# A change to a kernel

A Trainium2 kernel in raw Bass. Each change is traced through the code before it is run; then its result is given, and at the end why.

## The inputs

From the reference program:

~~~python
D_MODEL = 1024
BATCH = 1
SEQ = 512
DEPTH = 1
DEC_BATCH = 1
DEC_SEQ = 1024
PAST_LEN = 128
ATT_HEADS = 4
ATT_QK_DIM = 64
ATT_V_DIM = 2 * ATT_QK_DIM
ATT_WIDTH = ATT_HEADS * ATT_V_DIM
Q_BLOCK = 128
HG_HEADS = 4
HG_K = 128
HG_V = 128
HG_WIDTH = HG_HEADS * HG_V
HG_CHUNK = 64
MIX_WIDTH = ATT_WIDTH + HG_WIDTH
IN_SPLITS = (ATT_HEADS * 2 * ATT_QK_DIM, ATT_HEADS * 2 * ATT_QK_DIM, ATT_WIDTH,
             HG_HEADS * HG_K, HG_HEADS * HG_K, HG_HEADS * HG_K, HG_WIDTH, HG_WIDTH)
IN_WIDTH = sum(IN_SPLITS)
N_EXPERTS = 16
EC_CAPACITY = 2
EXPERT_FF = 1024
EPS = 1e-6
kernel_name = 'hybrid_diffattn_hgrn2_ec_encoder'
_drawn_inputs = setup_inputs
def setup_inputs(seed: int = 0) -> dict:
    key = jax.random.key(seed)
    ks = jax.random.split(key, 20)
    nrm = jax.random.normal
    f32 = jnp.float32
    return {
        'x_prompt': nrm(ks[0], (BATCH, SEQ, D_MODEL), f32),
        'x_sample': nrm(ks[1], (DEC_BATCH, DEC_SEQ, D_MODEL), f32),
        'norm_mix_g': 1.0 + 0.02 * nrm(ks[2], (DEPTH, D_MODEL), f32),
        'w_in': nrm(ks[3], (DEPTH, D_MODEL, IN_WIDTH), f32) * D_MODEL ** -0.5,
        'lambda_q1': 0.1 * nrm(ks[4], (DEPTH, ATT_QK_DIM), f32),
        'lambda_k1': 0.1 * nrm(ks[5], (DEPTH, ATT_QK_DIM), f32),
        'lambda_q2': 0.1 * nrm(ks[6], (DEPTH, ATT_QK_DIM), f32),
        'lambda_k2': 0.1 * nrm(ks[7], (DEPTH, ATT_QK_DIM), f32),
        'diff_subln_g': 1.0 + 0.02 * nrm(ks[8], (DEPTH, ATT_V_DIM), f32),
        'hgrn_lb': 0.5 * nrm(ks[9], (DEPTH, 2, HG_HEADS * HG_K), f32),
        'hgrn_norm_g': 1.0 + 0.02 * nrm(ks[10], (DEPTH, HG_V), f32),
        'w_out': nrm(ks[11], (DEPTH, MIX_WIDTH, D_MODEL), f32) * MIX_WIDTH ** -0.5,
        'norm_ffn_g': 1.0 + 0.02 * nrm(ks[12], (DEPTH, D_MODEL), f32),
        'w_router': nrm(ks[13], (DEPTH, D_MODEL, N_EXPERTS), f32) * D_MODEL ** -0.5,
        'w_gate': nrm(ks[14], (DEPTH, N_EXPERTS, D_MODEL, EXPERT_FF), f32) * D_MODEL ** -0.5,
        'w_up': nrm(ks[15], (DEPTH, N_EXPERTS, D_MODEL, EXPERT_FF), f32) * D_MODEL ** -0.5,
        'w_down': nrm(ks[16], (DEPTH, N_EXPERTS, EXPERT_FF, D_MODEL), f32) * EXPERT_FF ** -0.5,
        'final_norm_g': 1.0 + 0.02 * nrm(ks[17], (D_MODEL,), f32),
    }
def setup_inputs(seed=0):
    import zlib
    import numpy as np
    out = dict(_drawn_inputs(seed))
    spreads = {}
    factors = {'lambda_k1': 3.092,
     'lambda_q2': 3.058,
     'diff_subln_g': 4.29,
     'hgrn_norm_g': 4.728,
     'norm_ffn_g': 4.133,
     'final_norm_g': 2.872}
    for name, (base, spread) in spreads.items():
        noise = np.random.default_rng([zlib.crc32(name.encode()), seed]).standard_normal(out[name].shape)
        drawn = base * np.exp(spread * noise) if base else spread * noise
        out[name] = __import__('jax').numpy.asarray(drawn.astype(out[name].dtype))
    for name, factor in factors.items():
        out[name] = (out[name] * factor).astype(out[name].dtype)
    return out
~~~

## The kernel

This version passes the check below. Parts that the changes do not touch are left out, as marked.

~~~python
import itertools
from contextlib import ExitStack, contextmanager
from dataclasses import dataclass
import numpy as np
import concourse.bass as bass
from concourse import mybir
F32 = mybir.dt.float32
F32R = mybir.dt.float32r
I32 = mybir.dt.int32
U32 = mybir.dt.uint32
ALU = mybir.AluOpType
ACT = mybir.ActivationFunctionType
AX_X = mybir.AxisListType.X
P = 128
D = 1024
DT = D // P
BLK = 512
# ... lines 18 to 20 left out
T_SAMPLE, T_PROMPT = 1024, 512
N_TOK = T_SAMPLE + T_PROMPT
COL_AQ, COL_AK, COL_AV, COL_HQ, COL_HFF, COL_HFB, COL_HI, COL_HG = range(0, 8 * BLK, BLK)
HALF = DT // 2
CUTS = 2
EXPERTS = 16
FF = 1024
FT = FF // P
CAP_SAMPLE, CAP_PROMPT = 2 * T_SAMPLE // EXPERTS, 2 * T_PROMPT // EXPERTS
SLOTS = CAP_PROMPT + CAP_SAMPLE
EPS = 1e-6
LAM_INIT = 0.2
TOP = 8
GROUPS = [0, 96, 64]
# ... lines 35 to 37 left out
BIG = 3.0e38
# ... lines 39 to 44 left out
        half = 1 << (k - 1)
# ... lines 46 to 55 left out
        self.sem, self.end = sem, 0
class Signal:
    def __init__(self, line, per, ahead=True, times=HEADS):
        self.sem, self.per = line.sem, per
        self.fresh = ahead and line.end == 0
        self.start = per if self.fresh else line.end
        line.end = self.start + times * per
    def at(self, i, k):
        return i * self.per + (self.start + k + 1)
# ... lines 65 to 71 left out
        _, signal, k = self.uses[n - 1]
        return signal.sem, signal.at(i if n else i - 1, k)
@contextmanager
def semaphores(nc, prefix):
    made = {}
    def sem(name):
        if name not in made:
            made[name] = Line(nc.alloc_semaphore(f"{prefix}_{name}"))
        return made[name]
    yield sem
    nc.clear_and_free_semaphores([line.sem for line in made.values()])
    nc.all_engine_barrier()
class Carrier:
    def __init__(self, eng, cells, constant):
        self.eng, self.cells, self.constant, self.count = eng, cells, constant[:, 0:1], 0
    def __call__(self, part=slice(None)):
# ... lines 88 to 92 left out
        self.sem, self.shares, self.index = sem, shares, index
        rows = lambda first, end: slice(GROUPS[first], GROUPS[end] + EXPERTS)
        one, two, three, both = rows(0, 0), rows(1, 1), rows(2, 2), rows(2, 1)
        of_s, of_p = CAP_SAMPLE // TOP, CAP_PROMPT // TOP
# ... lines 97 to 99 left out
        last = [(three, table_last[three, :], r * TOP) for r in range(of_p)]
# ... lines 101 to 105 left out
        rows, table, column, what = self.steps[n]
# ... lines 107 to 115 left out
def start_signals(eng, signals):
    for s in signals:
        if s.fresh:
            eng.sem_inc(s.sem, s.start)
def build(nc, x_s, x_p, g_mix, w_in, lq1, lk1, lq2, lk2, subln, lb_cols, hg_norm, w_out, g_ffn,
          w_router, w_gate, w_up, w_down, g_final, masks_in, dist_in, ident_in, out_p, out_s):
    h2_dram = nc.dram_tensor("h2_rows", (N_TOK, D), F32, kind="Internal").ap()
    y_dram = nc.dram_tensor("y_rows", (N_TOK, D), F32, kind="Internal").ap()
    turned_dram = nc.dram_tensor("turned_rows", (D, T_PROMPT), F32, kind="Internal").ap()
    with ExitStack() as whole:
        keep = lambda name, shape, dt=F32: whole.enter_context(nc.sbuf_tensor(name, shape, dt))
        psum = whole.enter_context(nc.psum_tensor("psum", [P, 8 * BLK], F32))
        banks = [psum[:, b * BLK:(b + 1) * BLK] for b in range(8)]
# ... lines 129 to 142 stand in the diff
        self.ins, self.ident, self.minus_half, self.aff, self.shares = ins, ident, minus_half, aff, shares
        self.slope_cols = keep("slope_cols", [P, 2, HEADS])
        self.lb, self.one_minus_lb = keep("lb", [P, 2 * HEADS]), keep("one_minus_lb", [P, 2 * HEADS])
# ... lines 146 to 151 left out
        plain = lambda name: sem(name).sem
# ... lines 153 to 155 left out
    def load_ident(self, sp):
        sp.dma_start(self.ident[:], self.ins["ident"]).then_inc(self.ident_in, 16)
    def loads(self, sp):
        for n, name in enumerate(("lq1", "lk1", "lq2", "lk2")):
            sp.dma_start(self.lam_in[:, n, :], self.ins[name][0].partition_broadcast(P)).then_inc(self.loaded, 16)
        sp.dma_start(self.lb_raw[:], self.ins["lb_cols"]).then_inc(self.loaded, 16)
        sp.dma_start(self.att_g[:], self.ins["subln"].rearrange("o p -> p o")).then_inc(self.loaded, 16)
        sp.dma_start(self.hg_g[:], self.ins["hg_norm"].rearrange("o p -> p o")).then_inc(self.loaded, 16)
# ... lines 164 to 221 left out
def mixer_memory(nc, ctx):
    sb = lambda name, shape, dt=F32: ctx.enter_context(nc.sbuf_tensor(name, shape, dt))
    s, p, o = Memory(), Memory(), Memory()
    T, TP, KB = T_SAMPLE, T_PROMPT, 1024
    v, k_rows = sb("v_rows", [P, T // P, P]), sb("k_rows", [P, T // P, P])
    normed, squares = sb("normed", [P, BC, P]), sb("squares", [P, BLK])
# ... lines 228 to 236 left out
        m.v, m.k_rows, m.normed, m.squares, m.w_hi, m.w_lo, m.small, m.small_n = v, k_rows, normed, squares, w_hi, w_lo, small, small_n
# ... lines 238 to 242 left out
    of_s, of_p, of_o = overlay(nc, ctx, 64 * KB, (
        {"hT_hi": ([P, DT, T], F32R), "hT_lo": ([P, DT, T], F32R)},
        {"hP_hi": ([P, DT, TP], F32R), "hP_lo": ([P, DT, TP], F32R), "hP_raw": ([P, DT, TP], F32), "w_raw_p": ([P, 2, HALF, P], F32)},
        {"wo": ([P, 2, 2, HALF, D], F32R)}))
# ... lines 247 to 251 left out
    of_s, of_p, of_o = overlay(nc, ctx, 32 * KB, (
        {f"{name}{d}": ([P, T], F32) for name in ("q", "k", "f1", "state") for d in range(2)},
        {"mixT_p": ([P, 2 * HEADS, TP], F32), **{f"{name}{d}_p": ([P, TP], F32) for name in ("q", "k", "f1", "state") for d in range(2)}},
        {"mixT_held": ([P, 2 * HEADS, TP], F32), "h2_0": ([P, D], F32), "h2_1": ([P, D], F32), "h2T": ([P, DT, P], F32), "junk_o": ([P, D], F32)}))
    for m, of, end in ((s, of_s, ""), (p, of_p, "_p")):
# ... lines 257 to 260 left out
    o.h2, o.h2T, o.junk = [of_o["h2_0"], of_o["h2_1"]], of_o["h2T"], of_o["junk_o"]
    of_h, of_a, of_p, of_o = overlay(nc, ctx, 24 * KB, (
        {"land3": ([P, T], F32), "land4": ([P, T], F32), "w_raw_s": ([P, 2, HALF, P], F32), "gate": ([P, T], F32),
         "at": ([P, T // P, P], F32), "fup": ([P, 2, BLK], F32)},
        {f"{name}{n}": ([P, T], F32R) for name in ("q_hi", "q_lo", "k_both") for n in range(2)},
        {"gate_p": ([P, TP], F32), "at_p": ([P, TP // P, P], F32), "fup_p": ([P, 2, BLK], F32),
         **{f"{name}{n}_p": ([P, TP], F32R) for name in ("q_hi", "q_lo", "k_both") for n in range(2)}},
# ... lines 268 to 271 left out
    for m, of, end in ((s, of_h, ""), (p, of_p, "_p")):
        m.gate, m.at = of[f"gate{end}"], of[f"at{end}"]
        m.fup = [of[f"fup{end}"][:, d, :] for d in range(2)]
    for m, of, end in ((s, of_a, ""), (p, of_p, "_p")):
# ... lines 276 to 278 left out
    s.g_row, s.junk = (m_state[f"state{d}"] for d in range(2))
    spare = [s.mixT[:, n, :] for n in range(2 * HEADS)]
    p.xt, p.h, p.g_row, p.junk = spare[0:4], spare[4:6], s.g_row, s.junk
    p.turned = [tile.rearrange("p (n c) -> p n c", c=P) for tile in spare[6:8]]
    o.raw = [land[:, n, :] for n in range(3)]
    o.x1, o.xr, o.g_row, o.merging = [of_o["x1_0"], of_o["x1_1"]], [of_o["xr_0"], of_o["xr_1"]], of_o["g_row_o"], of_o["merging"]
    o.mixT = [s.mixT[:, :, t * P:(t + 1) * P] for t in range(T // P)] + [p.mixT[:, :, t * P:(t + 1) * P] for t in range(TP // P)]
    return s, p, o
def normalise(sem, g, T, x, g_mix, consts, tiles, mem, before=None, turned_dram=None):
    NT = T // P
    signal = lambda name, per: Signal(sem(f"n_{name}"), per, ahead=False, times=1)
    x_in = [signal(f"x_in{g}_{t}", 16) for t in range(NT)]
    g_in = before.signals["g_in"] if before else signal("g_in", 16)
    stored = [sem(f"n_stored{s}").sem for s in range(2)]
    squared, powed, scaled, summed = (signal(name, NT) for name in ("squared", "powed", "scaled", "summed"))
    turned, hi_done, lo_done = (signal(name, 2 * NT) for name in ("turned", "hi_done", "lo_done"))
    ss, ms, rstd = (mem.small_n[:, n, :] for n in range(3))
# ... lines 296 to 298 left out
    def load(sp, t):
        sp.dma_start(mem.xt[t][:], x[t * P:(t + 1) * P, :]).then_inc(x_in[t].sem, 16)
# ... lines 301 to 303 left out
        def body(step):
            kind, t = step
            if kind == "turn":
                if g == 0 and t == 0:
                    pe.wait_ge(consts.ident_in, 16)
                pe.wait_ge(scaled.sem, scaled.at(0, t))
                for b in range(2):
                    if t >= len(tiles):
                        read = hi_done if before else lo_done
                        pe.wait_ge(read.sem, read.at(0, 2 * (t - len(tiles)) + b))
                    elif before:
                        pe.wait_ge(before.signals["lo_done"].sem, before.signals["lo_done"].last(0))
                    for n in range(4):
                        mm = pe.transpose(bank(t, b)[:, n * P:(n + 1) * P],
                                          mem.h[t % H][:, (4 * b + n) * P:(4 * b + n + 1) * P], consts.ident[:])
                    mm.then_inc(turned.sem, 1)
# ... lines 320 to 364 left out
        def body(step):
            kind, t = step
            if kind == "square":
                pool.wait_ge(summed.sem, summed.at(0, t))
                pool.tensor_tensor(rstd[:, t:t + 1], ms[:, t:t + 1], consts.minus_half[:, 0:1], ALU.pow).then_inc(powed.sem, 1)
# ... lines 370 to 375 left out
    of = lambda tile, q: tile[:, 2 * q:2 * q + 2, :]
    def loads(sp):
        sp.wait_ge(before.proj.summed.sem, before.proj.summed.last(HEADS - 1))
        for q in range(QUARTERS):
            sp.dma_start(of(mem.hT_raw, q), of(turned_dram.rearrange("(n p) c -> p n c", p=P), q)).then_inc(loaded[q], 16)
    def scalar(act):
        def body(step):
            q = step[1]
            act.wait_ge(loaded[q], 16)
            act.copy(of(mem.hT_hi, q), of(mem.hT_raw, q)).then_inc(hi_done.sem, 1)
        return body
    def vector(dve):
        def body(step):
            q = step[1]
            dve.wait_ge(hi_done.sem, hi_done.at(0, q))
            dve.tensor_tensor(of(mem.hT_lo, q), of(mem.hT_raw, q), of(mem.hT_hi, q).bitcast(F32),
                              ALU.subtract).then_inc(lo_done.sem, 1)
        return body
    nothing = lambda eng: lambda step: None
# ... lines 395 to 397 left out
    def __init__(self, sem, T, cols, ring, by_dve, banks, w_in, mem, before=None, rows=None):
        self.cols, self.ring, self.mem, self.banks, self.before, self.rows = cols, ring, mem, banks, before, rows
# ... lines 400 to 422 left out
    def load(self, sp, j, column, u):
        part = self.w[:, (u % 2) * HALF:(u % 2 + 1) * HALF, self.cols[u // 2]:self.cols[u // 2] + BLK]
        src = part[:, :, 0:P] if column is None else part[:, :, P:][:, :, bass.ds(column, P)]
        if self.before and column is None and u < self.ring:
            if u < self.before.ring:
                last = self.before.units - self.before.ring + u
                sp.wait_ge(self.before.lo.sem, self.before.lo.at(HEADS - 1, last))
            else:
                sp.wait_ge(self.before.summed.sem, self.before.summed.last(HEADS - 1))
        sp.wait_ge(self.lo.sem, self.lo.at(j, u - self.ring))
        sp.dma_start(self.mem.w_raw[u % self.ring], src).then_inc(self.raw_in[u % self.ring].sem, 16)
# ... lines 434 to 446 left out
        tile, half = divmod(u, 2)
# ... lines 448 to 467 left out
        u, b, part = n // (CUTS * self.NB), n // CUTS % self.NB, n % CUTS
# ... lines 469 to 474 left out
def beside(slots, proj, lead=0):
    pieces = CUTS * proj.units * proj.NB
    out, done, passed = [("split", 0)], 0, 0
    counted = lambda step: step[0] not in ("squares", "mean")
    total = sum(map(counted, slots))
    for step in slots:
        out.append(step)
        passed += counted(step)
        upto = lead + (pieces - lead) * passed // total
        for n in range(done, upto):
            out += proj.piece(n)
        done = upto
    return out
def beside_at(slots, proj):
    out = [("split", 0)]
    for step in slots:
# ... lines 491 to 499 left out
    for step in host:
# ... lines 501 to 518 left out
    sem = ctx.enter_context(semaphores(nc, "m"))
# ... lines 520 to 540 left out
    for n, step in enumerate(s for s in h_p.stages[2] if s[0] in ("k_rows", "state")):
# ... lines 542 to 544 left out
    crossing, late = [], 2
    for step in a_s.stages[3]:
# ... lines 547 to 555 left out
    begun = 2 * CUTS * h_s.proj.NB
# ... lines 557 to 561 left out
    for step in a_p.stages[3]:
# ... lines 563 to 571 left out
        for step in turning(T_SAMPLE // P, 2):
            n[0](step)
        made(eng)
        for kind, step in opening:
# ... lines 576 to 597 left out
        for kind, step in ending:
# ... lines 599 to 602 left out
        for step in o_tiles:
# ... lines 604 to 606 left out
        def _(sp):
            load, load_g = n_s.loads
            load(sp, 0)
            load(sp, 1)
            consts.load_ident(sp)
            load_g(sp)
            for t in range(2, T_SAMPLE // P):
                load(sp, t)
            consts.loads(sp)
            load, _ = n_p.loads
            h_s.loads(sp, lambda: [load(sp, t) for t in range(T_PROMPT // P)])
            a_s.loads(sp)
            u_p.loads(sp)
            h_p.loads(sp)
            early, late = o.loads
            a_p.loads(sp, lambda: early(sp))
            late(sp)
        @block.tensor
        def _(pe):
            program(pe, [[k.tensor(pe) for k in pair] for pair in ((n_s, n_p), (h_s, h_p), (a_s, a_p), (u_p,))],
                    o.tensor(pe), consts.tensor)
        @block.scalar
        def _(act):
            program(act, [[k.scalar(act) for k in pair] for pair in ((n_s, n_p), (h_s, h_p), (a_s, a_p), (u_p,))],
                    o.scalar(act), consts.scalar)
        @block.vector
        def _(dve):
            program(dve, [[k.vector(dve) for k in pair] for pair in ((n_s, n_p), (h_s, h_p), (a_s, a_p), (u_p,))],
                    o.vector(dve), consts.vector)
        @block.gpsimd
        def _(pool):
            consts.halves(pool)
            program(pool, [[k.gpsimd(pool) for k in pair] for pair in ((n_s, n_p), (h_s, h_p), (a_s, a_p), (u_p,))],
                    o.gpsimd(pool), consts.gpsimd)
def hgrn(sem, g, T, w_in, masks_in, consts, banks, mem, after, rows):
    plain, sem = sem, lambda name: plain(f"h_{name}")
    NT, NB = T // P, T // BLK
    ident, lb, one_minus_lb, hg_g, carried, minus_half = (
        consts.ident, consts.lb, consts.one_minus_lb, consts.hg_g, consts.carried, consts.minus_half)
    X, FAR, TURN = banks[0:4], banks[4], banks[5]
# ... lines 647 to 659 left out
    squared = Signal(sem("squared"), NB)
# ... lines 661 to 665 left out
    mean = Signal(sem("mean"), NB)
    normed = Signal(sem("normed"), NB)
# ... lines 668 to 672 left out
    powed = Signal(sem("powed"), NB)
# ... lines 674 to 692 left out
        for step in slots:
# ... lines 694 to 710 left out
    ss, ms, rstd = (mem.small[:, n, :] for n in range(8, 11))
# ... lines 712 to 719 left out
        at = BLK - (BLK >> (k - 1))
# ... lines 721 to 724 left out
    def loads(sp, behind_ring=None):
        start_signals(sp, proj.raw_in)
        for u in range(proj.units):
            if u == proj.ring and behind_ring:
                behind_ring()
            proj.load(sp, 0, None, u)
        if after:
            sp.wait_ge(after.signals["biased"].sem, after.signals["biased"].last(HEADS - 1))
        sp.dma_start(mem.masks[:], masks_in).then_inc(mask_in, 16)
        with sp.Fori(0, HEADS - 1) as i:
            column = sp.snap(i * P)
            for u in range(proj.units):
                proj.load(sp, i + 1, column, u)
# ... lines 738 to 1027 left out
def attention(sem, g, T, w_in, dist_in, consts, banks, mem, before):
    plain, sem = sem, lambda name: plain(f"a_{name}")
    NT, NB = T // P, T // BLK
    ident, slope_cols, neg_lam, att_g, carried, minus_half = (
        consts.ident, consts.slope_cols, consts.neg_lam, consts.att_g, consts.carried, consts.minus_half)
# ... lines 1033 to 1045 left out
    squared = Signal(sem("squared"), NB)
# ... lines 1047 to 1052 left out
    normed = Signal(sem("normed"), NB)
    mixed = Signal(sem("mixed"), NB)
    taken = Signal(sem("taken"), 2)
    powed = Signal(sem("powed"), NB)
    last = proj.units * NB
# ... lines 1058 to 1091 left out
    for step in slots:
# ... lines 1093 to 1103 left out
    ss, ms, rstd, inv = small[:, 4, :], small[:, 5, :], small[:, 6, :], small[:, 7, :]
# ... lines 1105 to 1111 left out
    def loads(sp, behind_first=None):
        start_signals(sp, proj.raw_in)
        for u in range(proj.units):
            proj.load(sp, 0, None, u)
        if behind_first:
            behind_first()
        for held in (before.signals["summed_up"], before.signals["placed"]):
            sp.wait_ge(held.sem, held.last(HEADS - 1))
        sp.dma_start(mem.dist[:], dist_in).then_inc(dist_ready, 16)
        with sp.Fori(0, HEADS - 1) as i:
            column = sp.snap(i * P)
            for u in range(proj.units):
                proj.load(sp, i + 1, column, u)
# ... lines 1125 to 1313 left out
        def body(step, i, j):
            kind = step[0]
            if kind == "mean":
                b = step[1]
                pool.wait_ge(scales.sem, scales.at(i, 4 * b + 3))
                pool.wait_ge(normed.sem, normed.at(i, b - 1))
                pool.tensor_tensor(rstd[:, 0:BC], ms[:, 8:8 + BC], minus_half[:, 0:BC], ALU.pow).then_inc(powed.sem, 1)
# ... lines 1321 to 1324 left out
def project_out(sem, xs, w_out, g_ffn, w_router, consts, banks, mem, aff, aff_last, shares, index, index_cols, gate_cols, h2_dram, y_dram, before_h, before):
    NT = N_TOK // P
# ... lines 1327 to 1343 left out
    SUMS, TURNS, LOGITS, TURNED = (banks[6:8], banks[0:2]), banks[2:4], banks[4], banks[5]
# ... lines 1345 to 1399 left out
    def load(sp, n):
        sp.dma_start(mem.raw[slot[n]][:], w_out[0, order[n] * P:(order[n] + 1) * P, :]).then_inc(w_in[slot[n]], 16)
# ... lines 1402 to 1540 left out
        def body(step):
            kind, t = step[0:2]
            if kind == "mean":
                pool.wait_ge(mean, t + 1)
                pool.tensor_tensor(rstd[:, t:t + 1], ms[:, t:t + 1], minus_half[:, 0:1], ALU.pow).then_inc(powed, 1)
            elif kind == "back":
                pool.wait_ge(chosen.sem, chosen.ends[2])
                pool.tensor_copy(back_index[one, :], index[two, 0:P][:, ::-1]).then_inc(backed, 1)
                pool.tensor_copy(index_f[one, :], index[one, 0:P]).then_inc(backed, 1)
                pool.tensor_copy(index_f[three, low], index[three, FIRST]).then_inc(backed, 1)
            elif kind == "split":
                u = t
                pool.wait_ge(m_hi, u + 1)
                pool.tensor_tensor(mem.w_lo[:, u % 2, :, :], mixed_half(u),
                                  mem.w_hi[:, u % 2, :, :].bitcast(F32), ALU.subtract).then_inc(m_lo, 1)
        return body
    def vector(dve):
        def body(step):
# ... lines 1559 to 1600 left out
            elif kind == "merge":
# ... lines 1602 to 1610 left out
                dve.tensor_tensor(later[at], second, first, ALU.is_gt).then_inc(merged, 1)
                dve.scalar_tensor_tensor(apart[at], back_index[at], float(before), index_f[at], ALU.add,
                                         ALU.subtract).then_inc(merged, 1)
                for to in results:
                    dve.tensor_tensor(best[to], first, second, ALU.max).then_inc(merged, 1)
                dve.wait_ge(merged, done + 2)
                dve.tensor_tensor(apart[at], apart[at], later[at], ALU.mult).then_inc(merged, 1)
                done += 3 + len(results)
                dve.wait_ge(merged, done)
                for to in reversed(results):
                    dve.tensor_tensor(index_f[to], index_f[at], apart[at], ALU.add).then_inc(merged, 1)
                dve.wait_ge(columns_turned, t + 1)
                of = slice(0, EXPERTS)
                if t:
                    dve.tensor_scalar(index_cols[:, 0, :], SUMS[t][0][:, of], float(T_SAMPLE), None, ALU.add).then_inc(columns, 1)
# ... lines 1626 to 1636 stand in the diff
        raw = sb("raw", [P, RAW, FF])
        w_hi, w_lo = sb("we_hi", [P, PARTS, FF], F32R), sb("we_lo", [P, PARTS, FF], F32R)
        rows_p, rows_s = sb("rows_p", [P, D]), sb("rows_s", [P, D])
# ... lines 1640 to 1647 left out
        low_rows = sb("low_rows", [CAP_PROMPT, D])
        result_p, result_s = sb("result_p", [CAP_PROMPT, D]), sb("result_s", [P, D])
        carried_act = sb("carried_act", [P, 1])
        carried_pool = sb("carried_pool", [P, 6])
# ... lines 1652 to 1657 stand in the diff
        turned = Signal(sem("turned"), 2 * 4)
        x_hi_made, x_lo_made = Signal(sem("x_hi_made"), 2 * 4), Signal(sem("x_lo_made"), 2 * 4)
        gate_first, up_first = Signal(sem("gate_first"), 2 * 4), Signal(sem("up_first"), 2 * 4)
        gate_sum, silued = Signal(sem("gate_sum"), 2 * 4), Signal(sem("silued"), 2 * 4)
        up_sum, product = Signal(sem("up_sum"), 2 * 4), Signal(sem("product"), 2 * 4)
        hid_hi_made, hid_lo_made = Signal(sem("hid_hi_made"), 2 * 4), Signal(sem("hid_lo_made"), 2 * 4)
        scaled_low, scaled_p, scaled_s = (Signal(sem(s), 2 * 2) for s in ("scaled_low", "scaled_p", "scaled_s"))
        indexed = Signal(sem("indexed"), 4 + 2)
# ... lines 1666 to 1671 stand in the diff
        def pair_of_banks(p, stage, b):
            first = 4 * ((p + {"gate": 0, "up": 1}[stage]) % 2) + 2 * b
            both = psum[:, first * BLK:(first + 2) * BLK].rearrange("p (n c) -> p n c", c=BLK)
# ... lines 1675 to 1681 stand in the diff
            for p in range(2):
                for n in range(UNITS):
                    ahead = n + PARTS - 1
                    if ahead < UNITS:
                        out.append(("split", i, p, ahead))
                    elif not (last and p == 1):
                        out.append(("split", *next_of(i, p), ahead - UNITS))
                    out.append(("unit", i, p, n))
                    if n in after:
# ... lines 1691 to 1697 stand in the diff
            body("turn", 0, 0)
# ... lines 1699 to 1709 stand in the diff
            if p == 0:
                return [(parts[0][:, tiles, :], slice(CAP_PROMPT, TILE)), (parts[1][:, tiles, 0:CAP_PROMPT], slice(0, CAP_PROMPT))]
            return [(parts[1][:, tiles, CAP_PROMPT:SLOTS], slice(2 * CAP_PROMPT, TILE))]
        with nc.Block() as block:
# ... lines 1714 to 1722 stand in the diff
                            if n < 4 * Q:
                                w, h = (w_gate, w_up)[n // Q % 2], n // (2 * Q)
                                at = (n % Q) * 2 * P
                                src = w[0, bass.ds(e, 1), at:at + 2 * P, h * BLK:(h + 1) * BLK].rearrange("e (a p) f -> p (e a) f", p=P)
                                to = raw[:, s, :].rearrange("p (a f) -> p a f", f=BLK)
                            else:
# ... lines 1729 to 1736 stand in the diff
                def body(kind, i, p, n=None):
                    if kind == "turn":
                        pe.wait_ge(gathered.sem, gathered.at(i, 16 * p + 31))
# ... lines 1740 to 1747 left out
                    elif kind == "unit":
                        s = n % PARTS
                        pe.wait_ge(lo.sem, lo.at(i, p * UNITS + n))
                        if n < 4 * Q:
# ... lines 1752 to 1754 left out
                            elif n == Q:
                                pe.wait_ge(scaled_p.sem, scaled_p.at(i, 2 * p - 1))
# ... lines 1757 to 1790 left out
            def _(act):
                start_signals(act, [hi, x_hi_made, gate_first, up_first, silued, hid_hi_made, scaled_low, scaled_s])
                def body(kind, i, p, n=None):
# ... lines 1794 to 1817 left out
                    elif kind == "silu":
                        for e in (4 * p + 2 * n, 4 * p + 2 * n + 1):
                            act.wait_ge(gate_sum.sem, gate_sum.at(i, e))
                            part = silu[:, 2 * (e % 4):2 * (e % 4) + 2, :]
                            act.activation(part, part, ACT.Silu).then_inc(silued.sem, 1)
                    elif kind == "high":
                        act.wait_ge(used.sem, used.at(i, p * UNITS - 1))
                        for e in (4 * p + 2 * n, 4 * p + 2 * n + 1):
                            part = (slice(None), slice(2 * (e % 4), 2 * (e % 4) + 2), slice(None))
# ... lines 1827 to 1830 left out
                    elif kind == "result":
                        act.wait_ge(used.sem, used.at(i, p * UNITS + UNITS - 1))
                        act.wait_ge(written.sem, written.at(i, p - 1))
                        act.copy(carried_act[:], minus_half[:, 0:1])
                        for h in range(2):
                            act.activation(low_rows[:, h * BLK:(h + 1) * BLK], half(p, "down")[h][CAP_PROMPT:P, :], ACT.Copy,
                                           scale=gate_cols[CAP_PROMPT:P, 0, bass.ds(2 * i + p, 1)]).then_inc(scaled_low.sem, 1)
# ... lines 1838 to 1843 stand in the diff
                start_signals(dve, [lo, x_lo_made, gate_sum, up_sum, product, hid_lo_made, scaled_p])
                def body(kind, i, p, n=None):
                    if kind == "split":
                        dve.wait_ge(hi.sem, hi.at(i, p * UNITS + n))
# ... lines 1848 to 1863 left out
                    elif kind == "up":
                        for b in range(2):
# ... lines 1866 to 1869 left out
                            dve.tensor_tensor(part, part, second, ALU.add).then_inc(up_sum.sem, 1)
                        for b in range(2):
                            e = 4 * p + 2 * n + b
                            part = (slice(None), slice(2 * (e % 4), 2 * (e % 4) + 2), slice(None))
                            dve.wait_ge(up_sum.sem, up_sum.at(i, e))
                            dve.wait_ge(silued.sem, silued.at(i, e))
                            dve.tensor_tensor(hid[part], hid[part], silu[part], ALU.mult).then_inc(product.sem, 1)
                    elif kind == "low":
                        for e in (4 * p + 2 * n, 4 * p + 2 * n + 1):
                            part = (slice(None), slice(2 * (e % 4), 2 * (e % 4) + 2), slice(None))
# ... lines 1880 to 1883 left out
                    elif kind == "result":
                        for h in range(2):
                            dve.wait_ge(scaled_low.sem, scaled_low.at(i, 2 * p + h))
# ... lines 1887 to 1892 stand in the diff
                start_signals(pool, [indexed, written])
                carry = Carrier(pool, carried_pool, minus_half)
                def body(kind, i, p, n=None):
                    if kind == "gather":
# ... lines 1897 to 1899 left out
                        pool.tensor_copy(index_p[:, p:p + 1], index_cols[0:CAP_PROMPT, 0, e]).then_inc(indexed.sem, 1)
                        pool.tensor_copy(index_s[:, p:p + 1], index_cols[:, 1, e]).then_inc(indexed.sem, 1)
# ... lines 1902 to 1913 left out
                    elif kind == "result":
                        pool.wait_ge(scaled_p.sem, scaled_p.at(i, 2 * p + 1))
                        pool.wait_ge(scaled_s.sem, scaled_s.at(i, 2 * p + 1))
                        carry()
                        for rows, index in ((result_p, index_p), (result_s, index_s)):
                            pool.indirect_dma_start(y_dram, bass.IndirectOffsetOnAxis(ap=index[:, p:p + 1], axis=0), rows[:], None,
# ... lines 1920 to 1987 stand in the diff
    a = {name: np.ascontiguousarray(v) for name, v in inputs.items()}
    arrays = {
        "x_s": a["x_sample"].reshape(T_SAMPLE, D), "x_p": a["x_prompt"].reshape(T_PROMPT, D),
# ... lines 1991 to 2002 left out
    out_p = nc.dram_tensor("out_prompt", (T_PROMPT, D), F32, kind="ExternalOutput").ap()
# ... lines 2004 to 2007 left out
~~~

## The check

Each version is built for the chip and then run in the instruction-level simulator with its race detector on. The run must end, and the outputs must be finite and agree with the reference within bounds. A version can fail by a data race, a semaphore race, a deadlock, NaN or inf, wrong values, a read of memory that it has not written, or a refusal by the build. The simulator fills memory that was never written with NaN and refuses most reads of bytes that still belong to an earlier tile. The race detector takes semaphore waits and drains, with what follows from them, as order. Queue order serves between TensorE's matmuls and transposes, except in the row-tile case below; on another engine it does not order a compute instruction's write after an earlier compute instruction's read, whatever the distance. It also counts as data races, when nothing orders them, two engines on one PSUM bank and 32-partition quadrant, reads included; two matmuls from different row tiles of one tiling mode into one bank and quadrant; and two Pool instructions in which different Q7 cores both read or both write the same 16 partitions, the cores being counted from each operand's start partition. A wait on an engine's compute instruction covers its earlier compute instructions. Most reads of SBUF or PSUM bytes last written under another tensor's name are refused, padding included.

## Change 1, to the kernel above

~~~diff
--- before.py
+++ after.py
@@ -129,14 +129,13 @@
         ident = keep("ident", [P, P])
         aff, aff_last = keep("aff", [CHOICE_ROWS, T_SAMPLE // 2]), keep("aff_last", [CHOICE_ROWS, HALF_P])
         shares, index = keep("shares", [CHOICE_ROWS, P]), keep("index", [CHOICE_ROWS, P], U32)
-        index_cols, gate_cols = keep("index_cols", [P, 2, EXPERTS], I32), keep("gate_cols", [P, 2, EXPERTS])
+        index_cols, gate_cols = keep("index_cols", [P, 3, EXPERTS], I32), keep("gate_cols", [P, 2, EXPERTS])
         minus_half = keep("minus_half", [P, BC])
         with ExitStack() as mixer:
             mix(nc, mixer, x_s, x_p, g_mix, w_in, lq1, lk1, lq2, lk2, subln, lb_cols, hg_norm, w_out, g_ffn, w_router,
                 masks_in, dist_in, ident_in, ident, minus_half, psum, banks, aff, aff_last, shares, index, index_cols, gate_cols, h2_dram, y_dram, turned_dram)
         with ExitStack() as ffn:
-            experts(nc, ffn, w_gate, w_up, w_down, ident, minus_half, psum, banks, index_cols, gate_cols, h2_dram, y_dram)
-        finish(nc, g_final, minus_half, y_dram, out_p, out_s)
+            experts(nc, ffn, w_gate, w_up, w_down, g_final, ident, minus_half, psum, banks, index_cols, gate_cols, h2_dram, y_dram, out_p, out_s)
 class Constants:
     def __init__(self, nc, ctx, sem, ident, minus_half, aff, shares, ins):
         keep = lambda name, shape: ctx.enter_context(nc.sbuf_tensor(name, shape, F32))
@@ -1626,11 +1625,18 @@
                 else:
                     dve.tensor_copy(index_cols[:, 1, :], SUMS[t][0][:, of]).then_inc(columns, 1)
                 dve.tensor_copy(gate_cols[:, 1 - t, :], SUMS[t][1][:, of]).then_inc(columns, 1)
+                if t:
+                    dve.tensor_copy(index_cols[:, 2, :], SUMS[t][0][:, of]).then_inc(columns, 1)
         return body
     return Heads(None, (early, beside, tiles), (early_loads, late_loads), tensor, scalar, vector, gpsimd, {})
-def experts(nc, ctx, w_gate, w_up, w_down, ident, minus_half, psum, banks, index_cols, gate_cols, h2_dram, y_dram):
+def experts(nc, ctx, w_gate, w_up, w_down, g_final, ident, minus_half, psum, banks, index_cols, gate_cols, h2_dram, y_dram, out_p, out_s):
     RAW, PARTS, PAIRS, UNITS = 8, 4, EXPERTS // 2, 3 * DT
     Q = DT // 2
+    LATE, SLOTS_Y, NT = 4, 4, N_TOK // P
+    FIRST_LATE = EXPERTS - LATE
+    LOOPED = FIRST_LATE // 2
+    of_tiles = [16 + 9 * t // 2 for t in range(NT)]
+    of_late = [(62, 63), (67, 68), (89, 90)]
     with ExitStack() as c:
         sem = c.enter_context(semaphores(nc, "e"))
         sb = lambda name, shape, dt=F32: c.enter_context(nc.sbuf_tensor(name, shape, dt))
@@ -1652,6 +1658,20 @@
         index_p = sb("index_p", [CAP_PROMPT, 2], I32)
         index_s = sb("index_s", [P, 2], I32)
         index_both = sb("index_both", [P, 1], I32)
+        y, g_row, junk = sb("y", [P, SLOTS_Y, D]), sb("g_row", [P, D]), sb("junk", [P, D])
+        late_s, late_p = sb("late_s", [P, 2, D]), sb("late_p", [CAP_PROMPT, 2, D])
+        ss, ms, rstd = (sb(name, [P, NT + 2 * LATE]) for name in ("ss", "ms", "rstd"))
+        when = {**{q: u for q, u in enumerate(of_tiles)}, **{NT + 2 * f + part: us[part] for f, us in enumerate(of_late) for part in range(2)}}
+        in_turn = sorted(when, key=lambda q: when[q]) + [NT + 2 * LATE - 2, NT + 2 * LATE - 1]
+        rank = {q: n + 1 for n, q in enumerate(in_turn)}
+        beside = lambda u, later: [q for q in in_turn if when.get(q) == u - later]
+        def rows_at(q):
+            if q < NT:
+                return y[:, q % SLOTS_Y, :]
+            f, part = divmod(q - NT, 2)
+            return (late_p if part else late_s)[:, f % 2, :]
+        def column(of, q):
+            return of[0:CAP_PROMPT if q >= NT and (q - NT) % 2 else P, q:q + 1]
         raw_in = [Signal(sem(f"raw_in{s}"), 2 * 16 * UNITS // RAW) for s in range(RAW)]
         hi, lo = Signal(sem("hi"), 2 * UNITS), Signal(sem("lo"), 2 * UNITS)
         used = Signal(sem("used"), 2 * UNITS)
@@ -1666,6 +1686,10 @@
         gathered = Signal(sem("gathered"), 32 + 16, ahead=False)
         scattered = Signal(sem("scattered"), 2 * 32, ahead=False)
         written = Signal(sem("written"), 2)
+        plain = lambda name: sem(name).sem
+        y_in, y_out = [plain(f"y_in{s}") for s in range(SLOTS_Y)], [plain(f"y_out{s}") for s in range(SLOTS_Y)]
+        late_in, late_out = ([[plain(f"{name}{n}_{part}") for part in range(2)] for n in range(2)] for name in ("late_in", "late_out"))
+        g_in, squared, mean, powed, normed, last_sum = (plain(s) for s in ("g_in", "squared", "mean", "powed", "normed", "last_sum"))
         def half(p, stage):
             first = (p + {"gate": 0, "up": 1, "down": 0, "turn": 1}[stage]) % 2
             return banks[4 * first:4 * first + 4]
@@ -1675,7 +1699,7 @@
             return [both[:, :, part * SLOTS:(part + 1) * SLOTS] for part in range(2)]
         def next_of(i, p):
             return (i, 1) if p == 0 else (i + 1, 0)
-        def pair_steps(i, last):
+        def pair_steps(i, late, last):
             out = []
             after = {Q - 1: ("gate", 0), Q: ("silu", 0), 2 * Q - 1: ("up", 0), 2 * Q: ("high", 0), 2 * Q + 1: ("low", 0),
                      3 * Q - 1: ("gate", 1), 3 * Q: ("silu", 1), 4 * Q - 1: ("up", 1), 4 * Q: ("high", 1), 4 * Q + 1: ("low", 1)}
@@ -1691,7 +1715,10 @@
                         out.append((after[n][0], i, p, after[n][1]))
                     if n == 4 * Q + 2 and not (last and p == 1):
                         out.append(("turn", *next_of(i, p)))
-                out.append(("result", i, p))
+                    if late:
+                        u = (2 * i + p - FIRST_LATE) * UNITS + n
+                        out += [(kind, i, p, q) for later, kind in enumerate(("square", "mean", "norm")) for q in beside(u, later)]
+                out.append(("last" if last and p == 1 else "result", i, p))
             return out
         def run(eng, body):
             body("gather", 0, 0)
@@ -1699,11 +1726,12 @@
             body("gather", 0, 1)
             for n in range(PARTS - 1):
                 body("split", 0, 0, n)
-            with eng.Fori(0, PAIRS - 1) as i:
-                for step in pair_steps(i, False):
+            with eng.Fori(0, LOOPED) as i:
+                for step in pair_steps(i, False, False):
                     body(*step)
-            for step in pair_steps(PAIRS - 1, True):
-                body(*step)
+            for i in range(LOOPED, PAIRS):
+                for step in pair_steps(i, True, i == PAIRS - 1):
+                    body(*step)
         TILE = 2 * CAP_PROMPT + CAP_SAMPLE
         two_tiles = lambda bank: bank[:].rearrange("p (n c) -> p n c", c=TILE)
         def turned_parts(p, parts, tiles):
@@ -1714,9 +1742,22 @@
             @block.sync
             def _(sp):
                 start_signals(sp, raw_in)
-                def loads(i):
+                def load(t):
+                    s = t % SLOTS_Y
+                    if t == 0:
+                        sp.dma_start(g_row[:], g_final.partition_broadcast(P)).then_inc(g_in, 16)
+                        sp.wait_ge(written.sem, written.at(LOOPED - 1, 1))
+                    if t >= SLOTS_Y:
+                        sp.wait_ge(y_out[s], 16 * (t // SLOTS_Y))
+                    sp.dma_start(y[:, s, :], y_dram[t * P:(t + 1) * P, :]).then_inc(y_in[s], 16)
+                def store(t):
+                    s = t % SLOTS_Y
+                    to = out_s[t * P:(t + 1) * P, :] if t < T_SAMPLE // P else out_p[t * P - T_SAMPLE:(t + 1) * P - T_SAMPLE, :]
+                    sp.wait_ge(normed, rank[t])
+                    sp.dma_start(to, y[:, s, :]).then_inc(y_out[s], 16)
+                def loads(i, late):
                     for p in range(2):
-                        e = sp.snap(2 * i + p)
+                        e = 2 * i + p if late else sp.snap(2 * i + p)
                         for n in range(UNITS):
                             sp.wait_ge(lo.sem, lo.at(i, p * UNITS + n - RAW))
                             s = n % RAW
@@ -1729,8 +1770,20 @@
                                 at = (n - 4 * Q) * P
                                 src, to = w_down[0, bass.ds(e, 1), at:at + P, :].rearrange("e p f -> p e f"), raw[:, s:s + 1, :]
                             sp.dma_start(to, src).then_inc(raw_in[s].sem, 16)
-                with sp.Fori(0, PAIRS) as i:
-                    loads(i)
+                            if late:
+                                u = (e - FIRST_LATE) * UNITS + n
+                                for t in range(NT):
+                                    if of_tiles[t] == u - 10:
+                                        store(t)
+                                for t in range(NT):
+                                    if of_tiles[t] == u - 2:
+                                        load(t)
+                with sp.Fori(0, LOOPED) as i:
+                    loads(i, False)
+                for i in range(LOOPED, PAIRS):
+                    loads(i, True)
+                for s in range(SLOTS_Y):
+                    sp.wait_ge(y_out[s], 16 * (NT // SLOTS_Y))
             @block.tensor
             def _(pe):
                 start_signals(pe, [used, turned])
@@ -1838,6 +1891,27 @@
                         for h in range(2):
                             act.activation(result_s[:, h * BLK:(h + 1) * BLK], half(p, "down")[2 + h][:], ACT.Copy,
                                            scale=gate_cols[:, 1, bass.ds(2 * i + p, 1)]).then_inc(scaled_s.sem, 1)
+                    elif kind == "square":
+                        q = n
+                        if q < NT:
+                            act.wait_ge(y_in[q % SLOTS_Y], 16 * (q // SLOTS_Y + 1))
+                        elif q < NT + 2 * LATE - 2:
+                            f, part = divmod(q - NT, 2)
+                            act.wait_ge(late_in[f % 2][part], 16 * (f // 2 + 1))
+                        else:
+                            act.wait_ge(last_sum, (2, 6)[(q - NT) % 2])
+                        if rank[q] > 1:
+                            act.wait_ge(squared, rank[q] - 1)
+                        rows = rows_at(q)
+                        act.activation(junk[0:rows.shape[0], :], rows, ACT.Square, accum_out=column(ss, q)).then_inc(squared, 1)
+                    elif kind == "last":
+                        act.wait_ge(used.sem, used.at(i, p * UNITS + UNITS - 1))
+                        act.wait_ge(scaled_p.sem, scaled_p.at(i, 2 * p - 1))
+                        for h in range(2):
+                            act.activation(low_rows[:, h * BLK:(h + 1) * BLK], half(p, "down")[h][CAP_PROMPT:P, :], ACT.Copy,
+                                           scale=gate_cols[CAP_PROMPT:P, 0, EXPERTS - 1:EXPERTS]).then_inc(scaled_low.sem, 1)
+                        for q in in_turn[-2:]:
+                            body("square", i, p, q)
                 run(act, body)
             @block.vector
             def _(dve):
@@ -1887,6 +1961,39 @@
                             dve.scalar_tensor_tensor(result_p[:, h * BLK:(h + 1) * BLK], half(p, "down")[h][0:CAP_PROMPT, :],
                                                      gate_cols[0:CAP_PROMPT, 0, bass.ds(2 * i + p, 1)],
                                                      low_rows[:, h * BLK:(h + 1) * BLK], ALU.mult, ALU.add).then_inc(scaled_p.sem, 1)
+                    elif kind == "mean":
+                        dve.wait_ge(squared, rank[n])
+                        dve.tensor_scalar(column(ms, n), column(ss, n), 1.0 / D, EPS, ALU.mult, ALU.add).then_inc(mean, 1)
+                    elif kind == "norm":
+                        rows = rows_at(n)
+                        if rank[n] == 1:
+                            dve.wait_ge(g_in, 16)
+                        dve.wait_ge(powed, rank[n])
+                        dve.scalar_tensor_tensor(rows, rows, column(rstd, n), g_row[0:rows.shape[0], :],
+                                                 ALU.mult, ALU.mult).then_inc(normed, 1)
+                    elif kind == "last":
+                        of_s, of_p = in_turn[-2:]
+                        f, e = LATE - 1, slice(EXPERTS - 1, EXPERTS)
+                        dve.wait_ge(used.sem, used.at(i, p * UNITS + UNITS - 1))
+                        dve.wait_ge(late_in[f % 2][0], 16 * (f // 2 + 1))
+                        for h in range(2):
+                            part = rows_at(of_s)[:, h * BLK:(h + 1) * BLK]
+                            dve.scalar_tensor_tensor(part, half(p, "down")[2 + h][:], gate_cols[:, 1, e], part,
+                                                     ALU.mult, ALU.add).then_inc(last_sum, 1)
+                        dve.wait_ge(late_in[f % 2][1], 16 * (f // 2 + 1))
+                        for h in range(2):
+                            part = rows_at(of_p)[:, h * BLK:(h + 1) * BLK]
+                            dve.scalar_tensor_tensor(part, half(p, "down")[h][0:CAP_PROMPT, :], gate_cols[0:CAP_PROMPT, 0, e], part,
+                                                     ALU.mult, ALU.add).then_inc(last_sum, 1)
+                        body("mean", i, p, of_s)
+                        for h in range(2):
+                            part = rows_at(of_p)[:, h * BLK:(h + 1) * BLK]
+                            dve.wait_ge(scaled_low.sem, scaled_low.at(i, 2 * p + h))
+                            dve.wait_ge(last_sum, 3 + h)
+                            dve.tensor_tensor(part, part, low_rows[:, h * BLK:(h + 1) * BLK], ALU.add).then_inc(last_sum, 1)
+                        body("norm", i, p, of_s)
+                        body("mean", i, p, of_p)
+                        body("norm", i, p, of_p)
                 run(dve, body)
             @block.gpsimd
             def _(pool):
@@ -1920,68 +2027,57 @@
                                                     compute_op=ALU.add).then_inc(scattered.sem, 16)
                         pool.wait_ge(scattered.sem, scattered.at(i, 32 * p + 31))
                         pool.sem_inc(written.sem, 1)
-                def with_gathers(i, last):
+                def power(q):
+                    pool.wait_ge(mean, rank[q])
+                    pool.tensor_tensor(column(rstd, q), column(ms, q), minus_half[0:column(ms, q).shape[0], 0:1], ALU.pow).then_inc(powed, 1)
+                def fetch(f):
+                    e = FIRST_LATE + f - (f == LATE - 1)
+                    pool.wait_ge(written.sem, written.at(e // 2, e % 2))
+                    column_of = slice(FIRST_LATE + f, FIRST_LATE + f + 1)
+                    for part, (rows, of) in enumerate(((late_s, index_cols[:, 1, column_of]), (late_p, index_cols[0:CAP_PROMPT, 0, column_of]))):
+                        if f >= 2:
+                            pool.wait_ge(late_out[f % 2][part], 16 * (f // 2))
+                        pool.indirect_dma_start(rows[:, f % 2, :], None, y_dram, bass.IndirectOffsetOnAxis(ap=of, axis=0)
+                                                ).then_inc(late_in[f % 2][part], 16)
+                def put(f):
+                    column_of = slice(FIRST_LATE + f, FIRST_LATE + f + 1)
+                    if f == 0:
+                        for s in range(SLOTS_Y):
+                            pool.wait_ge(y_out[s], 16 * (NT // SLOTS_Y))
+                    for part, (rows, to, of) in enumerate(((late_s, out_s, index_cols[:, 1, column_of]),
+                                                           (late_p, out_p, index_cols[0:CAP_PROMPT, 2, column_of]))):
+                        if f:
+                            pool.wait_ge(late_out[(f - 1) % 2][part], 16 * ((f - 1) // 2 + 1))
+                        pool.wait_ge(normed, rank[NT + 2 * f + part])
+                        pool.indirect_dma_start(to, bass.IndirectOffsetOnAxis(ap=of, axis=0), rows[:, f % 2, :], None
+                                                ).then_inc(late_out[f % 2][part], 16)
+                def late_steps(f):
+                    of_items = [(power, q) for q in in_turn if q in when and f * UNITS <= when[q] < (f + 1) * UNITS]
+                    if f == LATE - 2:
+                        begun = [n for n, (_, q) in enumerate(of_items) if q < NT]
+                        return of_items[:begun[-3]] + [(fetch, 0), (fetch, 1)] + of_items[begun[-3]:]
+                    if f == LATE - 1:
+                        return [(put, 0), (fetch, 2), (put, 1)] + of_items + [(fetch, 3), (put, 2)]
+                    return of_items
+                body("gather", 0, 0)
+                body("gather", 0, 1)
+                with pool.Fori(0, LOOPED) as i:
                     for p in range(2):
                         body("result", i, p)
-                        if not last:
+                        body("gather", i + 1, p)
+                for f in range(LATE):
+                    i, p = divmod(FIRST_LATE + f, 2)
+                    for act_of, n in late_steps(f):
+                        act_of(n)
+                    if f < LATE - 1:
+                        body("result", i, p)
+                        if i + 1 < PAIRS:
                             body("gather", i + 1, p)
-                body("gather", 0, 0)
-                body("gather", 0, 1)
-                with pool.Fori(0, PAIRS - 1) as i:
-                    with_gathers(i, False)
-                with_gathers(PAIRS - 1, True)
-def finish(nc, g_final, minus_half, y_dram, out_p, out_s):
-    NT = N_TOK // P
-    SLOTS_Y = 4
-    with ExitStack() as c:
-        lines = c.enter_context(semaphores(nc, "f"))
-        sem = lambda name: lines(name).sem
-        sb = lambda name, shape: c.enter_context(nc.sbuf_tensor(name, shape, F32))
-        y, out, junk, g_row = sb("y", [P, SLOTS_Y, D]), sb("out", [P, SLOTS_Y, D]), sb("junk", [P, D]), sb("g_row", [P, D])
-        ss, ms, rstd = sb("ss", [P, NT]), sb("ms", [P, NT]), sb("rstd", [P, NT])
-        y_in, y_out = [sem(f"y_in{s}") for s in range(SLOTS_Y)], [sem(f"y_out{s}") for s in range(SLOTS_Y)]
-        g_in, squared, mean, powed, normed = sem("g_in"), sem("squared"), sem("mean"), sem("powed"), sem("normed")
-        with nc.Block() as block:
-            @block.sync
-            def _(sp):
-                sp.dma_start(g_row[:], g_final.partition_broadcast(P)).then_inc(g_in, 16)
-                for t in range(NT):
-                    if t >= SLOTS_Y:
-                        sp.wait_ge(normed, t - SLOTS_Y + 1)
-                    sp.dma_start(y[:, t % SLOTS_Y, :], y_dram[t * P:(t + 1) * P, :]).then_inc(y_in[t % SLOTS_Y], 16)
-            @block.scalar
-            def _(act):
-                def store(t):
-                    to = out_s[t * P:(t + 1) * P, :] if t < T_SAMPLE // P else out_p[t * P - T_SAMPLE:(t + 1) * P - T_SAMPLE, :]
-                    act.wait_ge(normed, t + 1)
-                    act.dma_start(to, out[:, t % SLOTS_Y, :]).then_inc(y_out[t % SLOTS_Y], 16)
-                for t in range(NT):
-                    act.wait_ge(y_in[t % SLOTS_Y], 16 * (t // SLOTS_Y + 1))
-                    if t:
-                        act.wait_ge(squared, t)
-                    act.activation(junk[:], y[:, t % SLOTS_Y, :], ACT.Square, accum_out=ss[:, t:t + 1]).then_inc(squared, 1)
-                    if t >= 2:
-                        store(t - 2)
-                store(NT - 2)
-                store(NT - 1)
-                for s in range(SLOTS_Y):
-                    act.wait_ge(y_out[s], 16 * (NT // SLOTS_Y))
-            @block.gpsimd
-            def _(pool):
-                for t in range(NT):
-                    pool.wait_ge(mean, t + 1)
-                    pool.tensor_tensor(rstd[:, t:t + 1], ms[:, t:t + 1], minus_half[:, 0:1], ALU.pow).then_inc(powed, 1)
-            @block.vector
-            def _(dve):
-                dve.wait_ge(g_in, 16)
-                for t in range(NT):
-                    dve.wait_ge(squared, t + 1)
-                    dve.tensor_scalar(ms[:, t:t + 1], ss[:, t:t + 1], 1.0 / D, EPS, ALU.mult, ALU.add).then_inc(mean, 1)
-                    dve.wait_ge(powed, t + 1)
-                    if t >= SLOTS_Y:
-                        dve.wait_ge(y_out[t % SLOTS_Y], 16 * (t // SLOTS_Y))
-                    dve.scalar_tensor_tensor(out[:, t % SLOTS_Y, :], y[:, t % SLOTS_Y, :], rstd[:, t:t + 1], g_row[:],
-                                             ALU.mult, ALU.mult).then_inc(normed, 1)
+                power(NT + 2 * LATE - 2)
+                power(NT + 2 * LATE - 1)
+                put(LATE - 1)
+                for part in range(2):
+                    pool.wait_ge(late_out[(LATE - 1) % 2][part], 16 * ((LATE - 1) // 2 + 1))
 def kernel(**inputs):
     import concourse.bacc as bacc
     from concourse.bass_utils import run_bass_kernel_spmd
~~~

### Trace

1. Hunks in order.
 - `index_cols` grows to three planes; `experts` now takes `g_final`, `out_p`, `out_s`; the `finish` call goes.
 - The merge step adds a DVE copy to plane 2 from SUMS[t][0].
 - Constants: LATE 4, FIRST_LATE 12, LOOPED 6, NT 12, UNITS 24.
 - New SBUF: y, g_row, junk, late_s, late_p, ss/ms/rstd; new plain semaphores.
 - Steps square/mean/norm and "last"; SP loads and stores tiles.
 - Pool: power, fetch, put. `finish` is removed.

2. Schedule numbers. `16 + 9 * t // 2` gives 16, 20, 25, 29, 34, 38, 43, 47, 52, 56, 61, 65. Late parts q=12..17 have when 62, 63, 67, 68, 89, 90. The turn order is 0..10, 12, 13, 11, 14, 15, 16, 17, 18, 19, so rank[11]=14 and rank[12]=12. Mean runs at when+1 and norm at when+2. The largest is 92, below 96, so every step is emitted. Squares, means, powers and norms all follow this one order, so `rank[q]` is the true count of each semaphore.

3. New copy in merge. Plane 0 holds the prompt index plus 1024 and plane 2 the plain index, which suits `out_p` of 512 rows. It is a DVE read of PSUM with one tensor input and a 4-byte output in SBUF: legal. No engine waits on `columns`. The experts block reads plane 2 only after the mixer.

4. Can SP stall? Store(t) comes at u = of+10 and needs norm at u = of+2. Raws through of+10 are already issued, while DVE at of+2 needs splits up to about of+5. Load(t) at of-2 needs store(t-4): for t=4 load is at 32 and store(0) at 26; for t=11 load is at 63 and store(7) at 57. Load(0) at u=14 waits `written.at(5, 1)`, expert 11, whose result needs none of the blocked raws. No cycle there.

5. Can Pool stall?
 - f=0: power(0), power(1), then result 12.
 - f=1: power(2..7), the last needing mean at u=48; then result 13. PE needs gather (7,1) only at u=66, so DVE reaches 48.
 - f=2: the items are 8, 9, 10, 12, 13, 11, 14, 15; `begun` is [0, 1, 2, 5] and `begun[-3]` is 1, so power(8), fetch 0, fetch 1, then the rest. Square 12 at u=62 gets its rows. Mean 15 is at 69, before result 14 is needed.
 - f=3: put 0 waits y_out at 48, and store(11) is at u=75. Fetch 2 waits late_out[0] at 16, then put 1, powers 16 and 17, fetch 3, put 2. The last powers need ranks 19 and 20, made in "last".
 No cycle.

6. The "last" step. DVE makes last_sum 1, 2 (sample) and 3, 4 (prompt), then 5, 6 after `last_sum, 3 + h`. ACT squares 18 at >=2 and 19 at >=6, after writing low_rows, which DVE awaits. No cross wait closes a loop. Junk writes are separated by `squared, rank[q] - 1`.

7. Slot reuse. Norm is in place, after mean has waited `squared`. Tile slots wait `y_out` before reload; late slots wait `late_out[f % 2]` at 16 for f = 2 and 3. Fetch 0 and 1 must finish reading y_dram before result 14 adds to it: powers 12..15 wait means that follow late_in, so that closes.

8. Output order. Put 0 waits every y_out at 48, and each later put waits the previous put of its part. A row chosen by two late experts ends with the higher expert's value, and fetch 3 includes experts up to 14, expert 15 being added on chip. Values therefore come out right even where a tile row was read halfway: any row of experts 12 to 15 is overwritten.

9. Removed order. The old `finish` stood behind the experts block, so no y_dram read could meet a scatter-add. Now SP issues `sp.dma_start(y[:, s, :], y_dram[t * P:(t + 1) * P, :])` for t=2 at u=23, t=3 at 27, t=4 at 32, and so on. Its only waits are expert 11's `written`, once, and y_out for t>=4. Pool's result 12 issues `indirect_dma_start(y_dram, ...)` with `compute_op=ALU.add` over the 128 sample and 64 prompt rows of expert 12. Is there an order either way?

10. Load before scatter? Before result 12 Pool has waited mean rank 2, which covers tiles 0 and 1 only. Result 12 otherwise waits scaled_p and scaled_s, from matmuls of units up to 23. Unit 23's raw is issued by SP before load(2), so its completion says nothing of load(2), still less of load(3).

11. Scatter before load? Load(2) follows lo of unit 15 and load(3) lo of unit 19, both earlier than expert 12's result. Load(4) follows lo 24 and y_out[0] at 16, and store(0) comes from norm at u=18. None waits `written.at(6, 0)`. PE's turn for expert 14 at u=42 would order loads from about t=9, not tiles 2 to 6.

12. Do the bytes overlap? Expert 12 takes 128 of 1024 sample rows, and tiles 2 to 6 cover rows 256 to 895, so some of them almost surely fall there. The add is a read and later write of those rows in DRAM; the Trainium skill, in DMA: Bandwidth & Descriptors, says only the completion semaphore orders DMAs and that nothing orders them across engines. Expert 13's scatter likewise meets the later loads: before it Pool waits only through power(7), while load(8) at u=50 and load(9) at 54 are free.

13. Other places. SBUF grows by about 40 KiB against a total that cannot be formed from the printed lines. The final waits cover y_out at 48 and both late_out lines before the clear, since put 3 waits late_out[0] at 32.

14. Weighing: the control flow and values hold. The fault met first is the unordered y_dram read of tiles 2 and on against expert 12's accumulating scatter. It is harmless in value but is an unordered read and write of the same DRAM bytes on every schedule. The forecast is a data race; what doubt remains is how the detector follows indirect DRAM accesses.

Verdict before the run: it fails with a data race (chance of passing: 30 in 100).

### Result

The version failed with a data race.

~~~text
RaceCondition: Single-core race (core 0)
WRITE(y_rows) without proper synchronization with prior op READ(y_rows) that updates e_y_in3 to 16, but this WRITE only waited on e_y_in3 >= 0 since its last clear or decrement (288 increments before that are not counted). Both are SDMA packets (numbered per (queue, engine) ring, over the whole run, in the order their producers registered them): prior is packets on HWDGE queue of SP (qSPDynamicHW) engines 0,1,2,3,4,5,6,7,8,9,10,11,12,13,14,15 (#529 on engine 0); current is packet #46 on SWDGE queue 0 (qPoolDynamic) engine 0: different DMA queues, and nothing but a waited semaphore orders packe [cut]
Prior Instruction I-10934 :  SP DMACopy out=[dt.float32@y_set+3072:[[4096, 128], [1, 1024]]] in=[dt.float32@y_rows_set+393216:[[1024, 128], [1, 1024]]] queue=qSPDynamicHW mode=Copy oob_is_err=True cce_op=AluOpType.bypass single_packet=False ant_dge_precooked=True  update:S[e_y_in3]+=16
Current Instruction I-15628 :  PL DMACopy out=[dt.float32@y_rows_set:[[1024, 1536], [1, 1024]]] in=[dt.float32@result_s_set:[[1024, 128], [1, 1024]], dt.int32@index_s_set:[[2, 128], [1, 1]], R[Pool_last_index_15626]] queue=qPoolDynamic mode=Copy oob_is_err=True cce_op=AluOpType.add single_packet=False ant_dge_precooked=False  update:S[e_scattered]+=16
~~~

## Trying a fix

Steps 9 and 10 found this. Offset 393216 is row 384, tile 3, read into slot 3 under `e_y_in3`; `index_s_set` at offset 0 is an even expert's scatter, 12's. Both directions of order are missing, likewise for expert 13. The message is cut at "packe".

~~~diff
--- before.py
+++ after.py
@@ -1636,4 +1636,6 @@
     FIRST_LATE = EXPERTS - LATE
     LOOPED = FIRST_LATE // 2
+    read_before = [(2, 3), (8, 9), ()]
+    read_behind = {4: FIRST_LATE, 10: FIRST_LATE + 1}
     of_tiles = [16 + 9 * t // 2 for t in range(NT)]
     of_late = [(62, 63), (67, 68), (89, 90)]
@@ -1750,4 +1752,6 @@
                     if t >= SLOTS_Y:
                         sp.wait_ge(y_out[s], 16 * (t // SLOTS_Y))
+                    if t in read_behind:
+                        sp.wait_ge(written.sem, written.at(read_behind[t] // 2, read_behind[t] % 2))
                     sp.dma_start(y[:, s, :], y_dram[t * P:(t + 1) * P, :]).then_inc(y_in[s], 16)
                 def store(t):
@@ -2071,4 +2075,6 @@
                         act_of(n)
                     if f < LATE - 1:
+                        for t in read_before[f]:
+                            pool.wait_ge(y_in[t % SLOTS_Y], 16 * (t // SLOTS_Y + 1))
                         body("result", i, p)
                         if i + 1 < PAIRS:
~~~

Tiles 0 to 3 now precede expert 12's scatter and 4 onward follow it; tiles up to 9 precede expert 13's, while 10 and 11 follow it and precede 14's through their powers. SP stops at units 32 and 59, with raws beyond those the results need already issued; loads 3 and 9 need only powers Pool has done. The main risk is a second race that the first hid, among the indirect fetches and puts. Chance of passing: 77 in 100.

The patched version passed the check.

The run confirms that the check finds no fault in the patched version, which was not run on a chip. The patch cures the fault for the check with real order: Pool waits for the loads of tiles 2 and 3 before expert 12's scatter, and for those of tiles 8 and 9 before expert 13's. The SP waits stand at units 36 and 63, not at 32 and 59, because `of_tiles[t] == u - 2` puts each load two units after its entry in `of_tiles`. By the code they add no order: `store(2)` at u = 35 and `store(8)` at u = 62 already wait for norms whose powers Pool runs only after the scatters of experts 12 and 13. Neither the SP waits nor the part for expert 13 was tested alone.

## Why change 1 failed

The deciding rule stands in the skill's DMA page and in the message: only a waited semaphore orders DMAs on different queues. Before the change, `finish` read `y_dram` in a block of its own behind the experts block, so every scatter had landed.

By the code a chip's output is likely unharmed: a disturbed row belongs to expert 12 or 13, is normalised on its own, and is overwritten by `put` after every `y_out` (not run).

On a chip. Only the checker objects to this; by the code and the pages no harm to the result on a chip follows (not run).

The trace in hindsight. Steps 10 and 11 decided it. Step 9 is false in "Its only waits are expert 11's `written`, once, and y_out for t>=4": the SP stream also waits `lo.at(i, p * UNITS + n - RAW)`, and `normed` in each `store`.

Step 4 is false in "Load(t) at of-2": `of_tiles[t] == u - 2` puts load(t) at of+2. Load(0) is therefore at u = 18, load(4) at 36 and load(11) at 67. Step 9's loads of tiles 2, 3 and 4 are at u = 27, 31 and 36. Step 11's `lo` waits for them are units 19, 23 and 28, and step 12's loads 8 and 9 are at u = 54 and 58. As to step 14's doubt, the message gives the scatter's output as all 1536 rows and does not say on which rows the two were compared, so it does not settle whether the overlap in step 12 hung on drawn indices.

Steps 11 and 12 are false in "tiles 2 to 6", and step 14 in "tiles 2 and on". `store(2)` at u = 35 waits `normed` for tile 2, whose `power(2)` Pool runs only after result 12 has waited `scattered`. So `load(4)` at u = 36 and all later loads follow expert 12's scatter, and only tiles 2 and 3 are unordered against it; the turn at u = 42 is not the first link.

For expert 13, step 12 names the right tiles, 8 and 9. `load(10)` at u = 63 comes after `store(8)` at 62, the first store whose power follows result 13, so it was ordered already. No run reported this second race by itself.

To carry over. When a later pass over a DRAM tensor is moved beside accumulating scatters into it, list for each load the scatters it must follow and those that must follow it, and find for each pair a waited semaphore or a chain of waits that runs through other engines. The check asks for it even where the values are later overwritten.
